# A change to a kernel

A Trainium2 kernel in Tile for eight cores. Each change is traced through the code before it is run; then its result is given, and at the end why.

## The inputs

From the reference program:

~~~python
D_MODEL = 2048
BATCH = 1
SEQ = 256
DEPTH = 1
GRID_W = 64
CTX_LEN = 256
GLA_HEADS = 8
GLA_DK = 64
GLA_DV = 128
GLA_RANK = 16
GLA_TAU = 16.0
GLA_CHUNK = 64
DIFF_HEADS = 8
DIFF_DQK = 64
DIFF_DV = 128
D_FF = 5632
CONV_W = 3
Q_BLOCK = 128
ROPE_THETA = 10000.0
EPS = 1e-6
GLA_QK = GLA_HEADS * GLA_DK
GLA_V = GLA_HEADS * GLA_DV
DIFF_QK = DIFF_HEADS * 2 * DIFF_DQK
DIFF_V = DIFF_HEADS * DIFF_DV
IN_SIZES = [GLA_QK, GLA_QK, GLA_V, GLA_V, GLA_RANK, GLA_RANK, DIFF_QK, DIFF_QK, DIFF_V]
D_IN = sum(IN_SIZES)
IN_OFFSETS = [int(v) for v in np.cumsum(IN_SIZES)[:-1]]
kernel_name = "hybrid_gla_diffattn_convffn_dit_block"
~~~

The reference program's inputs, by name, type and shape, before any split over the cores:

~~~text
x: bfloat16 [1, 256, 2048]
c: bfloat16 [1, 2048]
ctx: bfloat16 [1, 256, 2048]
c_ctx: bfloat16 [2048]
w_ada: bfloat16 [1, 2048, 12288]
b_ada: bfloat16 [1, 12288]
norm1_w: bfloat16 [1, 2048]
w_in: bfloat16 [1, 2048, 6176]
w_a_up_f: bfloat16 [1, 16, 512]
b_a_f: bfloat16 [1, 512]
w_a_up_b: bfloat16 [1, 16, 512]
b_a_b: bfloat16 [1, 512]
gla_onorm_w: bfloat16 [1, 128]
diff_qnorm_w: bfloat16 [1, 64]
diff_knorm_w: bfloat16 [1, 64]
lambda_q1: bfloat16 [1, 64]
lambda_k1: bfloat16 [1, 64]
lambda_q2: bfloat16 [1, 64]
lambda_k2: bfloat16 [1, 64]
diff_onorm_w: bfloat16 [1, 128]
w_proj_gla: bfloat16 [1, 1024, 2048]
w_proj_diff: bfloat16 [1, 1024, 2048]
w_gate: bfloat16 [1, 2048, 4096]
b_gate: bfloat16 [1, 4096]
w_out: bfloat16 [1, 2048, 2048]
norm2_w: bfloat16 [1, 2048]
w_up: bfloat16 [1, 2048, 11264]
conv_w: bfloat16 [1, 3, 11264]
conv_b: bfloat16 [1, 11264]
w_down: bfloat16 [1, 5632, 2048]
~~~

## The kernel

This version passes the check below.

~~~python
import math
import numpy as np
import concourse.bass as bass
from concourse import mybir
bf = mybir.dt.bfloat16
f32 = mybir.dt.float32
f16 = mybir.dt.float16
AF = mybir.ActivationFunctionType
OP = mybir.AluOpType
AX = mybir.AxisListType
EPS = 1e-6
D = 2048
LN8 = math.log(0.125)
UP, WG, WP, WO, WIA, WIB, XT, LO, HX, HC, ADA, QK = 0, 45056, 61440, 69632, 77824, 94208, 103424, 119808, 136192, 144448, 152704, 169088
U2 = 32768
def input_shard_spec():
    return {}
def _consts():
    import ml_dtypes
    bfl = ml_dtypes.bfloat16
    ident = np.eye(128, dtype=np.float32)
    rot = np.zeros((128, 128), np.float32)
    for m in range(128):
        if m % 32 < 16:
            rot[m + 16, m] = -1.0
        else:
            rot[m - 16, m] = 1.0
    inv = 10000.0 ** (-np.arange(16, dtype=np.float64) / 16)
    pos = np.arange(256)
    ang = np.zeros((128, 256))
    for p in range(128):
        d = p % 64
        t = (pos // 64) if d < 32 else (pos % 64)
        ang[p] = t * inv[d % 16]
    cf = np.concatenate([rot, np.cos(ang), np.sin(ang)], axis=1).astype(np.float16)
    blk = np.zeros((128, 128), np.float32)
    blk[:64, :64] = 1
    blk[64:, 64:] = 1
    msk = np.zeros((128, 8, 128), np.float32)
    i = np.arange(128)
    for n, m in enumerate([64, 32, 16, 8, 4, 2, 1]):
        msk[:, n, :] = (i[:, None] // (2 * m) == i[None, :] // (2 * m))
    msk[:, 7, :] = 0.25 * np.eye(128)
    cb = np.concatenate([ident, blk, msk.reshape(128, 1024)], axis=1).astype(bfl)
    return cf, cb
def kernel(tc, ins, outs):
    nc = tc.nc
    G = [list(range(8))]
    pid = nc.partition_id()
    V, S, P, T = nc.vector, nc.scalar, nc.gpsimd, nc.tensor
    cf_np, cb_np = _consts()
    cf_d = nc.inline_tensor(cf_np, name="cst_f16")
    cb_d = nc.inline_tensor(cb_np, name="cst_bf16")
    from contextlib import ExitStack
    es = ExitStack()
    big = es.enter_context(tc.sbuf_pool(name="big", bufs=1))
    psp = es.enter_context(tc.psum_pool(name="ps", bufs=1))
    sm = es.enter_context(tc.sbuf_pool(name="sm", bufs=1))
    def B(name, shape, dt, off):
        return big.tile(shape, dt, name=name, offset=off)
    def t(name, shape, dt):
        return sm.tile(shape, dt, name=name)
    NB = {"p": 2, "a": 2, "g": 2, "t": 1, "f": 1}
    def ps(name, shape, dt=f32, tag="a"):
        return psp.tile(shape, dt, name=name, tag=tag, bufs=NB[tag])
    def act(out, in_, func, **kw):
        S.activation(out, in_, func, **kw)
    def inv1p(out, in_):
        act(out, in_, AF.Ln, bias=1.0)
        act(out, out, AF.Exp, scale=-1.0)
    def rms_(out, in_, n):
        act(out, in_, AF.Ln, scale=1.0 / n, bias=epsT[0:in_.shape[0], :])
        return S.activation(out, out, AF.Exp, scale=-0.5)
    S.preload_act_table_set("natural_log_exp_and_others")
    dq_ = nc.sync
    wdep = mybir.DependencyInfo(mybir.DependencyClass.Sync, mybir.DependencyReason.DATA)
    ndep = mybir.DependencyInfo(mybir.DependencyClass.NoSync, mybir.DependencyReason.DATA)
    chain = []
    def order_after(inst, prev):
        tc.add_manual_dep(inst.ins, prev.ins.name, ndep, reason="issue order on one engine")
    def wload(out, in_, win=3, after=None):
        i_ = dq_.dma_start(out=out, in_=in_).ins
        if after is not None:
            tc.add_manual_dep(i_, after.name, wdep, reason="keep the queues free for an exchange")
        elif len(chain) >= win:
            tc.add_manual_dep(i_, chain[-win].name, wdep, reason="bound the number of weight loads in flight")
        chain.append(i_)
    xs = B("xs", [64, D], bf, HX)
    dq_.dma_start(out=xs[0:32, :], in_=ins["ctx"][0, bass.ds(pid * 32, 32), :])
    dq_.dma_start(out=xs[32:64, :], in_=ins["x"][0, bass.ds(pid * 32, 32), :])
    identb_t = t("identb", [128, 256], bf)
    S.dma_start(out=identb_t[:], in_=cb_d[:, 0:256])
    identb, blkb = identb_t[:, 0:128], identb_t[:, 128:256]
    svc = t("svc", [32, 128], bf)
    S.dma_start(out=svc[0:16, :], in_=ins["c"][0, :].rearrange("(r q) -> r q", q=128))
    S.dma_start(out=svc[16:32, :], in_=ins["c_ctx"][:].rearrange("(r q) -> r q", q=128))
    sv0 = t("sv0", [16, 128], bf)
    S.dma_start(out=sv0[0:12, :], in_=ins["b_ada"][0].rearrange("(j m) -> j m", j=6)[:, bass.ds(pid * 256, 256)].rearrange("j (r q) -> j r q", q=128))
    S.dma_start(out=sv0[12:14, :], in_=ins["norm1_w"][0, bass.ds(pid * 256, 256)].rearrange("(r q) -> r q", q=128))
    for rr, nm in ((14, "diff_knorm_w"), (15, "diff_qnorm_w")):
        P.dma_start(out=sv0[rr:rr + 1, :].rearrange("p (a b) -> p a b", a=2), in_=ins[nm][0:1, :].unsqueeze(1).to_broadcast([1, 2, 64]))
    epsT = t("epsT", [128, 1], f32)
    P.memset(epsT[:], EPS)
    onesb_t = t("onesb", [128, 128], bf)
    P.memset(onesb_t[:], 1.0)
    onesf_t = t("onesf", [128, 128], f32)
    P.memset(onesf_t[:], 1.0)
    onesb, onesf = onesb_t[:], onesf_t[:]
    wadav = ins["w_ada"][0].rearrange("(k p) n -> p k n", p=128)
    ada0 = B("ada0", [128, 16, 2, 256], bf, ADA)
    for kq in range(2):
        for j in range(2):
            wload(ada0[:, kq * 8:kq * 8 + 8, j, :], wadav[:, kq * 8:kq * 8 + 8, bass.ds(j * 2048 + pid * 256, 256)], win=4)
    winv = ins["w_in"][0].rearrange("(k p) n -> p k n", p=128)
    wiB = B("wiB", [128, 16, 288], bf, WIB)
    wiA = B("wiA", [128, 16, 512], bf, WIA)
    cb = t("cb", [128, 1024], bf)
    cf = t("cf", [128, 128 + 512], f16)
    def load_wa(j, base):
        for hk in range(2):
            wload(wiA[:, hk * 8:hk * 8 + 8, j * 128:j * 128 + 128], winv[:, hk * 8:hk * 8 + 8, bass.ds(base + pid * 128, 128)])
    wload(wiA[:, 0:8, 128:256], winv[:, 0:8, bass.ds(3104 + 1024 + pid * 128, 128)], win=8)
    sv = t("sv", [128, 128], bf)
    V.memset(sv[:], 0.0)
    sv2 = t("sv2", [128, 128], bf)
    V.memset(sv2[:], 0.0)
    R_BADA, R_N1, R_N2, R_BG, R_BA, R_GON, R_DON, R_QN, R_KN = 0, 12, 14, 16, 20, 21, 22, 15, 14
    R_CB, R_CW, R_CBT, R_CWT = 0, 10, 40, 41
    cps = ps("cps", [128, 32], bf, tag="t")
    T.transpose(cps[:, 0:32], svc[:], identb[0:32, 0:32])
    cT = t("cT", [128, 32], f32)
    ce = t("ce", [128, 32], f32)
    V.tensor_copy(out=cT[:], in_=cps[:])
    cea = S.activation(ce[:], cT[:], AF.Exp, scale=-1.0)
    V.tensor_scalar(ce[:], ce[:], 1.0, None, OP.add)
    V.reciprocal(ce[:], ce[:])
    V.tensor_mul(cT[:, 0:32], cT[:, 0:32], ce[:])
    c4 = t("c4", [128, 16, 4], bf)
    for i in range(2):
        V.tensor_copy(out=c4[:, :, 2 * i], in_=cT[:, 16 * i:16 * i + 16])
        c4i = V.tensor_sub(c4[:, :, 2 * i + 1], cT[:, 16 * i:16 * i + 16], c4[:, :, 2 * i])
    sqj = B("sqj", [64, D], bf, HX + 4096)
    ssx = t("ssx", [64, 1], f32)
    act(sqj[:], xs[:], AF.Square, accum_out=ssx[:])
    rst = t("rst", [64, 1], f32)
    order_after(cea, rms_(rst[:], ssx[:], D))
    dgr = t("dgr", [64, 64], f16)
    V.tensor_scalar(dgr[:], identb[0:64, 0:64], rst[:], None, OP.mult)
    xTm = B("xTm", [128, 2, 16, 32], f16, HC + 1024)
    xtp = [ps("xtp", [128, 8, 64]) for i in range(2)]
    for k in range(16):
        xtl = T.matmul(xtp[k // 8][:, k % 8, :], lhsT=xs[:, k * 128:k * 128 + 128], rhs=dgr[:], start=True, stop=True)
    for i in range(2):
        (V.tensor_copy if i == 0 else S.copy)(out=xTm[:, 1, i * 8:i * 8 + 8, :], in_=xtp[i][:, :, 32:64])
    for i in range(2):
        xtc_ = (V.tensor_copy if i == 0 else S.copy)(out=xTm[:, 0, i * 8:i * 8 + 8, :], in_=xtp[i][:, :, 0:32])
        if i == 0:
            xtc = xtc_
    xT = [B(f"xT{i}", [128, 8, 16, 32], f16, XT + 8192 * i) for i in range(2)]
    AB = t("AB", [128, 8, 2, 2, 2], f32)
    cps0 = ps("cps0", [128, 16], bf, tag="f")
    order_after(T.transpose(cps0[:], sv0[:], identb[0:16, 0:16]), xtl)
    svt0_ = t("svt0", [128, 16], f32)
    svt0 = svt0_[:]
    order_after(V.tensor_copy(out=svt0, in_=cps0[:]), xtc)
    nb0 = t("nb0", [128, 2], f32)
    V.tensor_scalar(nb0[:], svt0[:, 2:4], 1.0, None, OP.add)
    ev, mms = [], []
    def ada_mm(w, cols, n, name, tag="t"):
        p_ = ps(name, [128, 2, n], tag=tag)
        for h in range(2):
            for k in range(16):
                mms.append(T.matmul(p_[:, h, :], lhsT=w[:, k, h * 128:h * 128 + 128], rhs=c4[:, k, cols], start=(k == 0), stop=(k == 15)))
        return ada_ev(p_, n, name)
    def ada_ev(p_, n, name):
        s_ = t(name + "s", [128, 2, n], f32)
        if n == 2:
            i_ = V.tensor_copy(out=s_[:], in_=p_[:])
            order_after(i_, mgi)
        else:
            for h in range(2):
                i_ = V.tensor_copy(out=s_[:, h, :], in_=p_[h][:])
        ev.append(i_.ins)
        return s_
    a0p = [[ps(f"a0_{j}", [128, 4], tag="p"), ps(f"a0_{j}", [128, 4], tag="tf"[j])] for j in range(2)]
    for kq in range(2):
        for j in range(2):
            for h in range(2):
                for k in range(kq * 8, kq * 8 + 8):
                    mms.append(T.matmul(a0p[j][h][:], lhsT=ada0[:, k, j, h * 128:h * 128 + 128], rhs=c4[:, k, :], start=(k == 0), stop=(k == 15)))
    ABm = t("ABm", [128, 2, 2, 2], f32)
    for j in range(2):
        s_ = ada_ev(a0p[j], 4, f"a0_{j}")
        s4 = s_[:].rearrange("p h (c l) -> p c h l", l=2)
        o_ = ABm[:, 1 - j, :, :]
        V.tensor_add(o_, s4[:, :, :, 0], s4[:, :, :, 1])
        V.tensor_add(o_, o_, (nb0[:] if j == 1 else svt0[:, 0:2]).unsqueeze(1).to_broadcast([128, 2, 2]))
    abm = V.tensor_mul(ABm[:, 0, :, :], ABm[:, 0, :, :], svt0[:, 12:14].unsqueeze(1).to_broadcast([128, 2, 2]))
    wload(wiA[:, 8:16, 128:256], winv[:, 8:16, bass.ds(3104 + 1024 + pid * 128, 128)], after=abm.ins)
    wload(wiB[:, :, 64:128], winv[:, :, bass.ds(512 + pid * 64, 64)], after=abm.ins)
    wload(wiB[:, :, 128:160], winv[:, :, 3072:3104], after=abm.ins)
    with tc.collective(replica_groups=G, shared_outs=[xT[1][:], AB[:]], sems=2) as c:
        sx, sab = c.sems
        ix = c.remote_dma_broadcast_einops(xT[1][:].rearrange("p r k t -> p r (k t)"), xTm[:, 1, :, :].rearrange("p k t -> p (k t)"), remote_sem=sx, repeat="R p f -> S p R f")
        iab = c.remote_dma_broadcast_einops(AB[:].rearrange("p r a c h -> p r (a c h)"), ABm[:].rearrange("p a c h -> p (a c h)"), remote_sem=sab, repeat="R p f -> S p R f")
        c.wait_inc(sx, ix, acquire=[xT[1][:]])
        c.wait_inc(sab, iab, acquire=[AB[:]])
    with tc.collective(replica_groups=G, shared_outs=[xT[0][:]], sems=1) as c:
        (sc_,) = c.sems
        ic = c.remote_dma_broadcast_einops(xT[0][:].rearrange("p r k t -> p r (k t)"), xTm[:, 0, :, :].rearrange("p k t -> p (k t)"), remote_sem=sc_, repeat="R p f -> S p R f")
        c.wait_inc(sc_, ic, acquire=[xT[0][:]])
    msk = cb[:]
    dq_.dma_start(out=cf[:], in_=cf_d[:, :])
    q = dq_
    q.dma_start(out=sv[R_N2:R_N2 + 2, :], in_=ins["norm2_w"][0, bass.ds(pid * 256, 256)].rearrange("(r q) -> r q", q=128))
    q.dma_start(out=sv[R_BG:R_BG + 4, :], in_=ins["b_gate"][0].rearrange("(j m) -> j m", j=2)[:, bass.ds(pid * 256, 256)].rearrange("j (r q) -> j r q", q=128))
    for i, nm in enumerate(("b_a_f", "b_a_b")):
        q.dma_start(out=sv[R_BA:R_BA + 1, 64 * i:64 * i + 64], in_=ins[nm][0:1, bass.ds(pid * 64, 64)])
    for rr, nm in ((R_GON, "gla_onorm_w"), (R_DON, "diff_onorm_w")):
        q.dma_start(out=sv[rr:rr + 1, :], in_=ins[nm][0:1, :])
    Wa = t("Wa", [128, 128], bf)
    V.memset(Wa[:], 0.0)
    q.dma_start(out=Wa[64:80, 0:64], in_=ins["w_a_up_f"][0, :, bass.ds(pid * 64, 64)])
    q.dma_start(out=Wa[80:96, 64:128], in_=ins["w_a_up_b"][0, :, bass.ds(pid * 64, 64)])
    load_wa(0, 3104)
    wload(wiB[:, :, 0:64], winv[:, :, bass.ds(pid * 64, 64)])
    load_wa(3, 1024)
    load_wa(2, 3104 + 2048)
    dq_.dma_start(out=cb[:], in_=cb_d[:, 256:1280])
    rotf, cosT, sinT = cf[:, 0:128], cf[:, 128:384], cf[:, 384:640]
    wload(wiB[:, :, 160:288], winv[:, :, bass.ds(2048 + pid * 128, 128)])
    lamb = t("lamb", [128, 4, 64], bf)
    for i, nm in enumerate(("lambda_q1", "lambda_q2", "lambda_k1", "lambda_k2")):
        q.dma_start(out=lamb[:, i, :], in_=ins[nm][0, :].partition_broadcast(128))
    adaj = {}
    def load_ada(j, off, after=None):
        adaj[j] = B(f"ada{j}", [128, 16, 256], bf, off)
        for hk in range(2):
            wload(adaj[j][:, hk * 8:hk * 8 + 8, :], wadav[:, hk * 8:hk * 8 + 8, bass.ds(j * 2048 + pid * 256, 256)], after=after)
    load_ada(2, ADA)
    load_ada(4, ADA + 8192)
    wg = B("wg", [128, 16, 512], bf, WG)
    wgv = ins["w_gate"][0].rearrange("(k p) n -> p k n", p=128)
    for g in range(2):
        for hk in range(2):
            wload(wg[:, hk * 8:hk * 8 + 8, g * 256:g * 256 + 256], wgv[:, hk * 8:hk * 8 + 8, bass.ds(g * 2048 + pid * 256, 256)])
    xo = t("xo", [128, 2, 256], bf)
    dq_.dma_start(out=xo[:], in_=ins["x"][0].rearrange("(a p) n -> p a n", p=128)[:, :, bass.ds(pid * 256, 256)])
    wp = B("wp", [128, 2, 8, 256], bf, WP)
    for i, nm in enumerate(("w_proj_gla", "w_proj_diff")):
        wload(wp[:, i, :, :], ins[nm][0].rearrange("(k p) n -> p k n", p=128)[:, :, bass.ds(pid * 256, 256)])
    qt = B("qt", [128, 8, 256], bf, QK)
    kt = B("kt", [128, 8, 256], bf, QK + 4096)
    P.memset(qt[:], 0.0)
    P.memset(kt[:], 0.0)
    def warm(n, prev, rhs):
        w_ = ps("warm", [128, 512], tag="f")
        for _ in range(n):
            i_ = T.matmul(w_[:], lhsT=identb, rhs=rhs, start=True, stop=True)
            order_after(i_, prev)
            prev = i_
        return prev
    warm(8, mms[-1], qt[:, 0:2, :].rearrange("p a b -> p (a b)"))
    hx = B("hx", [128, 16, 256], f16, HX)
    hc = B("hc", [128, 16, 256], f16, HC)
    last_hi = None
    for ci, h_ in ((0, hx), (1, hc)):
        for k in range(16):
            a_ = AB[:, k // 2, 0, ci, k % 2:k % 2 + 1]
            b_ = AB[:, k // 2, 1, ci, k % 2:k % 2 + 1]
            o_ = h_[:, k, :].rearrange("p (r t) -> p r t", t=32)
            i_ = xT[1 - ci][:, :, k, :]
            if k % 3 != 2 and k % 5 != 4:
                last_hi = V.tensor_scalar(o_, i_, a_, b_, OP.mult, OP.add)
            elif k % 3 != 2:
                P.tensor_scalar(o_, i_, a_, b_, OP.mult, OP.add)
            else:
                act(o_, i_, AF.Identity, scale=a_, bias=b_)
        if ci == 0:
            first_hi = last_hi
    def group(name, w, c0, m, ci, tag="p"):
        p_ = ps(name, [128, 256], tag=tag)
        h_ = (hx, hc)[ci]
        for k in range(16):
            i_ = T.matmul(p_[0:m, :], lhsT=w[:, k, c0:c0 + m], rhs=h_[:, k, :], start=(k == 0), stop=(k == 15))
        gmm.append(i_)
        return p_
    gmm = []
    kr = B("kr", [128, 512], f16, LO)
    qr = B("qr", [128, 256], f16, LO + 1024)
    def qk_norm(n, p_, wcol, out):
        sq = B(f"sq{n}", [128, 256], bf, LO + 1536 + 512 * n)
        act(sq[:], p_[:], AF.Square)
        sp = ps("nsp", [128, 256], tag="f")
        T.matmul(sp[:], lhsT=blkb, rhs=sq[:], start=True, stop=True)
        rq = B(f"rq{n}", [128, 256], f32, LO + 3072 + 1024 * n)
        rms_(rq[:], sp[:], 64)
        V.scalar_tensor_tensor(out=out, in0=p_[:], scalar=svt0[:, wcol:wcol + 1], in1=rq[:], op0=OP.mult, op1=OP.mult)
    def rope(n, src, out):
        rp_ = ps("rotp", [128, 256], tag="f")
        T.matmul(rp_[:], lhsT=rotf, rhs=src, start=True, stop=True)
        t1 = B(f"t1{n}", [128, 256], f32, LO + 6144 + 1024 * n)
        t2 = B(f"t2{n}", [128, 256], f32, LO + 8192 + 1024 * n)
        (P if n == 0 else V).tensor_tensor(out=t1[:], in0=src, in1=cosT, op=OP.mult)
        V.tensor_tensor(out=t2[:], in0=rp_[:], in1=sinT, op=OP.mult)
        V.tensor_add(out, t1[:], t2[:])
    p_dk = group("dk", wiA, 128, 128, 0, "a")
    svp = ps("svp", [128, 128], bf, tag="t")
    order_after(T.transpose(svp[:], sv[:], identb), gmm[-1])
    svt = t("svt", [128, 128], f32)
    order_after(V.tensor_copy(out=svt[:], in_=svp[:]), first_hi)
    dw = t("dw", [128, 1], f32)
    V.tensor_scalar(dw[:], svt[:, R_DON:R_DON + 1], 0.8, None, OP.mult)
    kn = B("kn", [128, 256], f16, LO + 10240)
    qn = B("qn", [128, 256], f16, LO + 10752)
    qk_norm(0, p_dk, R_KN, kn[:])
    rope(0, kn[:], kr[:, 256:512])
    p_k = group("gk", wiB, 64, 96, 0)
    gaT = B("gaT", [128, 2, 256], bf, U2 + 11264)
    S.copy(out=gaT[64:96, 1, :], in_=p_k[64:96, :])
    K2 = B("K2", [128, 256], bf, U2 + 10752)
    V.tensor_copy(out=K2[0:64, :], in_=p_k[0:64, :])
    S.copy(out=K2[64:128, ::-1], in_=p_k[0:64, :])
    p_dkc = group("dkc", wiA, 128, 128, 1, "a")
    qk_norm(2, p_dkc, R_KN, kr[:, 0:256])
    p_kc = group("gkc", wiB, 64, 96, 1)
    S.copy(out=gaT[64:96, 0, :], in_=p_kc[64:96, :])
    K2c = t("K2c", [128, 256], bf)
    V.tensor_copy(out=K2c[0:64, :], in_=p_kc[0:64, :])
    S.copy(out=K2c[64:128, :], in_=p_kc[0:64, :])
    zp = ps("zp", [128, 2, 256], tag="g")
    for g in (1, 0):
        T.matmul(zp[0:64, g, :], lhsT=Wa[64:96, 0:64], rhs=gaT[64:96, g, :], start=True, stop=True)
        T.matmul(zp[64:128, g, :], lhsT=Wa[64:96, 64:128], rhs=gaT[64:96, g, ::-1], start=True, stop=True)
    p_dq = group("dq", wiA, 0, 128, 0, "a")
    qk_norm(1, p_dq, R_QN, qn[:])
    rope(1, qn[:], qr[:])
    p_q = group("gq", wiB, 0, 64, 0)
    Q2 = B("Q2", [128, 256], bf, U2 + 10240)
    V.tensor_copy(out=Q2[0:64, :], in_=p_q[0:64, :])
    S.copy(out=Q2[64:128, ::-1], in_=p_q[0:64, :])
    ba = svt[:, R_BA:R_BA + 1]
    az = B("az", [128, 2, 256], f32, 32768)
    mz = B("mz", [128, 2, 256], f32, 34816)
    beta = t("beta", [128, 2, 256], f32)
    act(az[:], zp[:], AF.Abs, bias=ba)
    V.tensor_scalar(mz[:], zp[:], ba, 0.0, OP.add, OP.min)
    act(az[:], az[:], AF.Exp, scale=-1.0)
    act(az[:], az[:], AF.Ln, bias=1.0)
    for g in (0, 1):
        V.tensor_tensor_scan(beta[:, g, :], mz[:, g, :], az[:, g, :], 0.0, OP.add, OP.subtract)
    bc, bx = beta[:, 0, :], beta[:, 1, :]
    bend = t("bend", [128, 1], f32)
    V.tensor_scalar(bend[:], bc[:, 255:256], 1.0 / 16, None, OP.mult)
    Fc = t("Fc", [128, 256], bf)
    act(Fc[0:64, :], bc[0:64, :], AF.Exp, scale=-1.0 / 16, bias=bend[0:64, :])
    act(Fc[64:128, ::-1], bc[64:128, :], AF.Exp, scale=-1.0 / 16, bias=bend[64:128, :])
    kcT = t("kcT", [128, 256], bf)
    V.tensor_mul(kcT[:], K2c[:], Fc[:])
    kcp = ps("kcp", [128, 2, 128], bf, tag="t")
    for i in range(2):
        T.transpose(kcp[:, i, :], kcT[:, i * 128:i * 128 + 128], identb)
    kcs = t("kcs", [128, 2, 128], bf)
    V.tensor_copy(out=kcs[:], in_=kcp[:])
    lnc = t("lnc", [128, 1], f32)
    V.memset(lnc[:], LN8)
    E0 = t("E0", [128, 256], bf)
    act(E0[:], bx, AF.Exp, scale=1.0 / 16, bias=lnc[:])
    qxp = t("qxp", [128, 256], bf)
    V.tensor_mul(qxp[0:64, :], Q2[0:64, :], E0[0:64, :])
    V.tensor_mul(qxp[64:128, ::-1], Q2[64:128, :], E0[64:128, :])
    Dl = B("Dl", [128, 8, 2, 128], f32, 103424)
    Fl = B("Fl", [128, 2, 8, 128], bf, 111616)
    for l in range(8):
        m = 128 >> l
        nb = 256 // (2 * m)
        src = bx.rearrange("p (n h m) -> p n h m", h=2, m=m)
        dst = Dl[:, l, :, :].rearrange("p h (n m) -> p n h m", m=m)
        for h in range(2):
            (V if l < 4 else P).tensor_tensor(out=dst[:, :, h, :], in0=src[:, :, h, :], in1=src[:, :, 1, 0:1].to_broadcast([128, nb, m]), op=OP.subtract)
    act(Fl[:, 0, :, :], Dl[:, :, 0, :], AF.Exp, scale=-1.0 / 16)
    act(Fl[:, 1, :, :], Dl[:, :, 1, :], AF.Exp, scale=1.0 / 16, bias=lnc[:])
    for l in range(8):
        m = 128 >> l
        def vw(a, h):
            return a.rearrange("p (n h m) -> p n h m", h=2, m=m)[:, :, h, :]
        for r0, st_ in ((0, 1), (64, -1)):
            lqt = V.tensor_tensor(out=vw(qt[r0:r0 + 64, l, ::st_], 1), in0=vw(Q2[r0:r0 + 64, :], 1),
                            in1=Fl[r0:r0 + 64, 1, l, :].rearrange("p (n m) -> p n m", m=m), op=OP.mult)
            (P if l < 4 else V).tensor_tensor(out=vw(kt[r0:r0 + 64, l, ::st_], 0), in0=vw(K2[r0:r0 + 64, :], 0),
                            in1=Fl[r0:r0 + 64, 0, l, :].rearrange("p (n m) -> p n m", m=m), op=OP.mult)
    yab = t("yab", [128, 2, 256], bf)
    def onorm(op_, name):
        osq = B(name + "sq", [128, 256], bf, U2 + (2048 if name == "d" else 2560))
        act(osq[:], op_[:], AF.Square)
        sp_ = ps(name + "sp", [128, 256], tag="a" if name == "d" else "g")
        T.matmul(sp_[:], lhsT=onesb, rhs=osq[:], start=True, stop=True)
        rr = B(name + "rr", [128, 256], f32, U2 + (0 if name == "d" else 1024))
        rms_(rr[:], sp_[:], 128)
        return rr
    lp = t("lp", [128, 2, 64], f32)
    order_after(V.tensor_mul(lp[:], lamb[:, 0:2, :], lamb[:, 2:4, :]), lqt)
    le = t("le", [128, 2], f32)
    V.tensor_reduce(out=le[:], in_=lp[:], axis=AX.X, op=OP.add)
    act(le[:], le[:], AF.Exp)
    nlam = t("nlam", [128, 1], f32)
    V.tensor_sub(nlam[:], le[:, 1:2], le[:, 0:1])
    V.tensor_scalar(nlam[:], nlam[:], -0.2, None, OP.add)
    Pm = B("Pm", [128, 2, 2, 512], bf, 144448)
    aT = B("aT", [128, 4, 256], bf, 150592)
    for i in range(2):
        sums = t(f"sums{i}", [128, 2], f32)
        for m in range(2):
            sp = ps("sp", [128, 512])
            T.matmul(sp[:], lhsT=qr[m * 64:m * 64 + 64, i * 128:i * 128 + 128], rhs=kr[m * 64:m * 64 + 64, :], start=True, stop=True)
            mx = t(f"mx{i}{m}", [128, 1], f32)
            V.reduce_max(out=mx[:], in_=sp[:], axis=AX.X)
            V.tensor_scalar(mx[:], mx[:], -0.125, None, OP.mult)
            act(Pm[:, i, m, :], sp[:], AF.Exp, scale=0.125, bias=mx[:], accum_out=sums[:, m:m + 1])
        rc = t(f"rc{i}", [128, 2], f32)
        V.reciprocal(rc[:], sums[:])
        V.tensor_mul(rc[:, 1:2], rc[:, 1:2], nlam[:])
        dgs = []
        for m in range(2):
            d_ = B(f"dgs{i}{m}", [128, 128], bf, HC + 4096 + 256 * (2 * i + m))
            V.tensor_scalar(d_[:], identb, rc[:, m:m + 1], None, OP.mult)
            dgs.append(d_)
        ap_ = ps("ap_", [128, 4, 128])
        for n in range(4):
            for m in range(2):
                T.matmul(ap_[:, n, :], lhsT=Pm[:, i, m, n * 128:n * 128 + 128], rhs=dgs[m][:], start=(m == 0), stop=(m == 1))
        S.copy(out=aT[:, :, i * 128:i * 128 + 128], in_=ap_[:])
    vt = t("vt", [128, 4, 256], bf)
    for n in (0, 1, 2, 3):
        p_ = ps("v", [128, 256], tag="p")
        h_ = (hc, hx)[n // 2]
        for k in range(16):
            T.matmul(p_[:], lhsT=h_[:, k, (n % 2) * 128:(n % 2) * 128 + 128], rhs=wiA[:, k, 256:512], start=(k == 0), stop=(k == 15))
        S.copy(out=vt[:, n, :], in_=p_[:])
    dvt, gvt = vt[:, :, 0:128], vt[:, :, 128:256]
    stp = ps("stp", [128, 128], tag="g")
    for i in range(2):
        T.matmul(stp[:], lhsT=kcs[:, i, :], rhs=gvt[:, i, :], start=(i == 0), stop=(i == 1))
    st = t("st", [128, 128], bf)
    S.copy(out=st[:], in_=stp[:])
    Smm = B("Smm", [128, 2, 8, 128], bf, 115712)
    def rev(ap3, i):
        hi_ = 255 - i * 128
        lo_ = hi_ - 128
        return slice(hi_, lo_ if lo_ >= 0 else None, -1)
    for i in range(2):
        f_ = slice(i * 128, i * 128 + 128)
        b_ = rev(None, i)
        for hh in range(2):
            sc = ps("sc", [128, 4, 128], tag="g")
            for n in range(4):
                l = 1 + hh * 4 + n
                if l < 8:
                    T.matmul(sc[:, n, :], lhsT=kt[:, l, f_], rhs=qt[:, l, f_], start=True, stop=True)
                else:
                    T.matmul(sc[:, n, :], lhsT=K2[0:64, f_], rhs=Q2[0:64, f_], start=True, stop=True)
            V.tensor_tensor(out=Smm[:, i, hh * 4:hh * 4 + 4, :].rearrange("p a b -> p (a b)"), in0=sc[:].rearrange("p a b -> p (a b)"),
                            in1=msk[:, hh * 512:hh * 512 + 512], op=OP.mult)
    xc = ps("xc", [128, 2, 128], tag="g")
    T.matmul(xc[:, 0, :], lhsT=kt[:, 0, 0:128], rhs=qt[:, 0, 128:256], start=True, stop=True)
    T.matmul(xc[:, 1, :], lhsT=kt[:, 0, 128:256], rhs=qt[:, 0, 0:128], start=True, stop=True)
    Xc = t("Xc", [128, 2, 128], bf)
    S.copy(out=Xc[:], in_=xc[:])
    og = ps("og", [128, 256], tag="g")
    for i in range(2):
        f_ = slice(i * 128, i * 128 + 128)
        o_ = og[:, f_]
        T.matmul(o_, lhsT=st[:], rhs=qxp[:, f_], start=True, stop=False)
        T.matmul(o_, lhsT=gvt[:, 3 - i, :], rhs=Xc[:, 1 - i, :], start=False, stop=False)
        for l in range(8):
            T.matmul(o_, lhsT=gvt[:, 2 + i, :], rhs=Smm[:, i, l, :], start=False, stop=(l == 7))
    p_gr = group("gr", wiB, 160, 128, 0)
    egr = B("egr", [128, 256], f32, U2 + 5120)
    act(egr[:], p_gr[:], AF.Exp, scale=-1.0)
    inv1p(egr[:], egr[:])
    Gg = B("Gg", [128, 256], f32, U2 + 6144)
    V.tensor_mul(Gg[:], p_gr[:], egr[:])
    od = ps("od", [128, 256])
    for n in range(4):
        T.matmul(od[:], lhsT=dvt[:, n, :], rhs=aT[:, n, :], start=(n == 0), stop=(n == 3))
    rd = onorm(od, "d")
    yabd = V.scalar_tensor_tensor(out=yab[:, 1, :], in0=od[:], scalar=dw[:], in1=rd[:], op0=OP.mult, op1=OP.mult)
    rg = onorm(og, "g")
    V.tensor_mul(rg[:], rg[:], og[:])
    V.scalar_tensor_tensor(out=yab[:, 0, :], in0=rg[:], scalar=svt[:, R_GON:R_GON + 1], in1=Gg[:], op0=OP.mult, op1=OP.mult)
    gt = B("gt", [128, 4, 256], f32, 119808)
    for j in range(4):
        p_ = group(f"gate{j}", wg, j * 128, 128, 0, tag="p")
        nb_ = t(f"nb{j}", [128, 1], f32)
        V.tensor_scalar(nb_[:], svt[:, R_BG + j:R_BG + j + 1], -1.0, None, OP.mult)
        act(gt[:, j, :], p_[:], AF.Exp, scale=-1.0, bias=nb_[:])
        inv1p(gt[:, j, :], gt[:, j, :])
    wo = B("wo", [128, 16, 256], bf, WO)
    wov = ins["w_out"][0].rearrange("(k p) n -> p k n", p=128)
    for hk in range(2):
        wload(wo[:, hk * 8:hk * 8 + 8, :], wov[:, hk * 8:hk * 8 + 8, bass.ds(pid * 256, 256)], after=yabd.ins if hk else None)
    load_ada(3, HC, after=yabd.ins)
    cbv = ins["conv_b"][0].rearrange("(g m) -> g m", g=2)
    cwv = ins["conv_w"][0].rearrange("j (g m) -> (j g) m", g=2)
    for v_, r_, n in ((cbv, R_CB, 2), (cwv, R_CW, 6)):
        q.dma_start(out=sv2[r_:r_ + 2 * n, :], in_=v_[:, bass.ds(pid * 704 + 416, 256)].rearrange("a (r q) -> r a q", q=128))
        q.dma_start(out=sv2[r_ + 2 * n:r_ + 3 * n, 0:32], in_=v_[:, bass.ds(pid * 704 + 672, 32)])
        q.dma_start(out=sv2[r_ + 2 * n:r_ + 3 * n, 32:128], in_=v_[:, bass.ds(pid * 704, 96)])
        q.dma_start(out=sv2[r_ + 3 * n:r_ + 5 * n, :], in_=v_[:, bass.ds(pid * 704 + 96, 256)].rearrange("a (r q) -> r a q", q=128))
    for g in range(2):
        q.dma_start(out=sv2[R_CBT:R_CBT + 1, 64 * g:64 * g + 64], in_=ins["conv_b"][0:1, bass.ds(g * 5632 + pid * 704 + 352, 64)])
        q.dma_start(out=sv2[R_CWT:R_CWT + 3, 64 * g:64 * g + 64], in_=ins["conv_w"][0, :, bass.ds(g * 5632 + pid * 704 + 352, 64)])
    upv = ins["w_up"][0].rearrange("(k p) n -> p k n", p=128)
    up = B("up", [128, 16, 1408], bf, UP)
    def load_up(part, hk, after=None):
        for d_, src, w_ in (((0, 416, 288), (704, 5632 + 352, 352)), ((288, 0, 416), (1056, 5632, 352)))[part]:
            wload(up[:, hk * 8:hk * 8 + 8, d_:d_ + w_], upv[:, hk * 8:hk * 8 + 8, bass.ds(src + pid * 704, w_)], after=after)
    yall = [B(f"yall{i}", [128, 8, 256], bf, XT + 4096 * i) for i in range(2)]
    with tc.collective(replica_groups=G, shared_outs=[yall[0][:], yall[1][:]], sems=2) as c:
        incs = [c.remote_dma_broadcast_einops(yall[i][:], yab[:, i, :], remote_sem=c.sems[i], repeat="R p f -> S p R f") for i in range(2)]
        for i in range(2):
            c.wait_inc(c.sems[i], incs[i], acquire=[yall[i][:]])
    mg = [B(f"mg{h}", [128, 256], bf, LO + 12288 + 512 * h) for h in range(2)]
    pj = {}
    for h in range(2):
        for ty in range(2):
            pj[ty, h] = ps("pj", [128, 256], tag="gp"[ty])
            for k in range(8):
                lpj = T.matmul(pj[ty, h][:], lhsT=wp[:, ty, k, h * 128:h * 128 + 128], rhs=yall[ty][:, k, :], start=(k == 0), stop=(k == 7))
            mt = B(f"mt{ty}{h}", [128, 256], f32, LO + 8192 + 1024 * (ty * 2 + h))
            V.tensor_mul(mt[:], pj[ty, h][:], gt[:, ty * 2 + h, :])
            pj[ty, h] = mt
        mgi = V.tensor_add(mg[h][:], pj[0, h][:], pj[1, h][:])
    for hk in range(2):
        load_up(0, hk, after=mgi.ins)
    ad = {}
    def ada_vec(j):
        s_ = ada_mm(adaj[j], slice(0, 2), 2, f"ad{j}")
        ad[j] = t(f"adv{j}", [128, 2], f32)
        V.tensor_add(ad[j][:], s_[:, :, 0], s_[:, :, 1])
        V.tensor_add(ad[j][:], ad[j][:], svt0[:, 2 * j:2 * j + 2])
    m0 = len(mms)
    ada_vec(2)
    order_after(mms[m0], lpj)
    ada_vec(4)
    svp2 = ps("svp2", [128, 128], bf, tag="t")
    T.transpose(svp2[:], sv2[:], identb)
    svt2 = t("svt2", [128, 128], f32)
    V.tensor_copy(out=svt2[:], in_=svp2[:])
    A2 = t("A2", [128, 2], f32)
    V.scalar_tensor_tensor(out=A2[:], in0=ad[4][:], scalar=1.0, in1=svt[:, R_N2:R_N2 + 2], op0=OP.add, op1=OP.mult)
    xop = ps("xop", [128, 2, 256], bf, tag="t")
    for h in range(2):
        for i in range(2):
            T.transpose(xop[:, h, i * 128:i * 128 + 128], xo[:, i, h * 128:h * 128 + 128], identb)
    xoT = t("xoT", [128, 2, 256], bf)
    S.copy(out=xoT[:], in_=xop[:])
    idf = t("idf", [128, 128], f32)
    P.tensor_copy(out=idf[:], in_=identb)
    mall = [B(f"mall{h}", [128, 8, 256], bf, QK + 4096 * h) for h in range(2)]
    with tc.collective(replica_groups=G, shared_outs=[mall[0][:], mall[1][:]], sems=2) as c:
        incs = [c.remote_dma_broadcast_einops(mall[h][:], mg[h][:], remote_sem=c.sems[h], repeat="R p f -> S p R f") for h in range(2)]
        for h in range(2):
            c.wait_inc(c.sems[h], incs[h], acquire=[mall[h][:]])
    xn = t("xn", [128, 2, 256], f32)
    yp = [t(f"yp{h}", [128, 258], bf) for h in range(2)]
    xsq = B("xsq", [128, 2, 256], bf, LO + 13312)
    wop = [ps("wop", [128, 256], tag="p") for h in range(2)]
    for part in range(2):
        if part:
            ada_vec(3)
        for h in range(2):
            for r_ in range(8):
                lwo = T.matmul(wop[h][:], lhsT=wo[:, 2 * r_ + part, h * 128:h * 128 + 128], rhs=mall[part][:, r_, :],
                         start=(part == 0 and r_ == 0), stop=(part == 1 and r_ == 7))
    ypi = []
    for h in range(2):
        V.scalar_tensor_tensor(out=xn[:, h, :], in0=wop[h][:], scalar=ad[2][:, h:h + 1], in1=xoT[:, h, :], op0=OP.mult, op1=OP.add)
        act(xsq[:, h, :], xn[:, h, :], AF.Square)
        V.tensor_copy(out=yp[h][:, 256:257], in_=ad[3][:, h:h + 1])
        V.tensor_sub(yp[h][:, 257:258], ad[3][:, h:h + 1], yp[h][:, 256:257])
        ypi.append(V.tensor_scalar(yp[h][:, 0:256], xn[:, h, :], A2[:, h:h + 1], None, OP.mult).ins)
    s2p = ps("s2p", [128, 2], tag="t")
    for i in range(2):
        for h in range(2):
            T.matmul(s2p[:, i:i + 1], lhsT=xsq[:, h, i * 128:i * 128 + 128], rhs=onesb[:, 0:1], start=(h == 0), stop=(h == 1))
    s2 = t("s2", [128, 2], f32)
    V.tensor_copy(out=s2[:], in_=s2p[:])
    yg = [B(f"yg{h}", [128, 8, 258], bf, HX + 4128 * h) for h in range(2)]
    s2all = t("s2all", [128, 8, 2], f32)
    with tc.collective(replica_groups=G, shared_outs=[yg[0][:], yg[1][:], s2all[:]], sems=3) as c:
        incs = [c.remote_dma_broadcast_einops(d_[:], s_, remote_sem=c.sems[n], repeat="R p f -> S p R f")
                for n, (d_, s_) in enumerate(((yg[0], yp[0][:]), (yg[1], yp[1][:]), (s2all, s2[:])))]
        for n, d_ in enumerate((yg[0], yg[1], s2all)):
            c.wait_inc(c.sems[n], incs[n], acquire=[d_[:]])
    warm(8, lwo, cb[:, 0:512])
    for hk in range(2):
        load_up(1, hk, after=ypi[1])
    wdv = ins["w_down"][0].rearrange("(r f) n -> f r n", f=704)
    wd = []
    for i in range(6):
        m = 128 if i < 5 else 64
        w_ = B(f"wd{i}", [m, 8, 256], bf, WIA + 4096 * i)
        for p0, p1, c0 in ((0, 32, 672), (32, 128, 0)) if i == 2 else ((0, m, (416, 544, 0, 96, 224, 352)[i]),):
            wload(w_[p0:p1], wdv[c0:c0 + p1 - p0, :, bass.ds(pid * 256, 256)])
        wd.append(w_)
    load_ada(5, ADA + 8192)
    FT = XT + 8192
    acs, ga = [], [B(f"gat{i}", [128 if i < 5 else 64, 8, 256], bf, WG + 4096 * i) for i in range(6)]
    def up_mm(p_, i, g, part):
        for r_ in range(8):
            k = 2 * r_ + part
            c_ = g * 768 + i * 128 if i < 5 else 640
            l_ = up[:, k, c_:c_ + 128]
            T.matmul(p_[:], lhsT=l_, rhs=yg[part][:, r_, :], start=(part == 0 and r_ == 0), stop=(part == 1 and r_ == 7))
    upp = {}
    for i in range(2):
        for g in range(2):
            upp[i, g] = ps("upp", [128, 258], tag="pg"[g])
            up_mm(upp[i, g], i, g, 0)
    sa = t("sa", [128, 2], f32)
    V.tensor_reduce(out=sa[:], in_=s2all[:].rearrange("p r t -> p t r"), axis=AX.X, op=OP.add)
    act(sa[:], sa[:], AF.Ln, scale=1.0 / D, bias=epsT[:])
    act(sa[:], sa[:], AF.Exp, scale=-0.5)
    dg2 = B("dg2", [128, 2, 128], f32, FT + 20160)
    for i in range(2):
        V.tensor_scalar(dg2[:, i, :], identb, sa[:, i:i + 1], None, OP.mult)
    r2p = ps("r2p", [128, 256])
    T.matmul(r2p[:], lhsT=onesf, rhs=dg2[:].rearrange("p a b -> p (a b)"), start=True, stop=True)
    r2R = B("r2R", [128, 256], f32, FT + 19136)
    r2c = S.copy(out=r2R[:], in_=r2p[:])
    order_after(S.preload_act_table_set("silu_and_others"), r2c)
    def conv(p_, i, g):
        if i < 5:
            cbc = svt2[:, R_CB + 2 * i + g:R_CB + 2 * i + g + 1]
            cw = [svt2[:, R_CW + i * 6 + j * 2 + g:R_CW + i * 6 + j * 2 + g + 1] for j in range(3)]
        else:
            cbc = svt2[:, R_CBT:R_CBT + 1]
            cw = [svt2[:, R_CWT + j:R_CWT + j + 1] for j in range(3)]
        u = big.tile([128, 258], bf, name="u", tag="u", bufs=3, offset=FT)
        sc = big.tile([128, 3], f32, name="scol", tag="scol", bufs=3, offset=FT + 1632)
        V.tensor_reduce(out=sc[:, 0:1], in_=p_[:, 256:258], axis=AX.X, op=OP.add)
        V.tensor_mul(u[:, 1:257], p_[:, 0:256], r2R[:])
        V.tensor_scalar(u[:, 0:258:257], sc[:, 0:1].to_broadcast([128, 2]), -1.0, None, OP.mult)
        P.tensor_add(sc[:, 1:2], cw[0], cw[1])
        P.tensor_add(sc[:, 1:2], sc[:, 1:2], cw[2])
        V.scalar_tensor_tensor(out=sc[:, 2:3], in0=sc[:, 0:1], scalar=sc[:, 1:2], in1=cbc, op0=OP.mult, op1=OP.add)
        a1 = big.tile([128, 256], f32, name="a1", tag="a1", bufs=3, offset=FT + 1728)
        a2 = big.tile([128, 256], f32, name="a2", tag="a2", bufs=4, offset=FT + 4800)
        act(a1[:], u[:, 1:257], AF.Identity, scale=cw[1], bias=sc[:, 2:3])
        V.scalar_tensor_tensor(out=a1[:], in0=u[:, 0:256], scalar=cw[0], in1=a1[:], op0=OP.mult, op1=OP.add)
        V.scalar_tensor_tensor(out=a2[:], in0=u[:, 2:258], scalar=cw[2], in1=a1[:], op0=OP.mult, op1=OP.add)
        return a2
    for i in range(6):
        ac = B(f"ac{i}", [128 if i < 5 else 64, 256], bf, FT + 10944 + 512 * i)
        res = []
        for g in range(2 if i < 5 else 1):
            if (i, g) not in upp:
                upp[i, g] = ps("upp", [128, 258], tag="pg"[g])
                up_mm(upp[i, g], i, g, 0)
            up_mm(upp[i, g], i, g, 1)
            res.append(conv(upp[i, g], i, g))
        sg = big.tile([128, 256], f32, name="sg", tag="sg", bufs=2, offset=FT + 8896)
        if i < 5:
            act(sg[:], res[0][:], AF.Silu)
            V.tensor_mul(ac[:], sg[:], res[1][:])
        else:
            act(sg[64:128, :], res[0][0:64, :], AF.Silu)
            V.tensor_mul(ac[:], sg[64:128, :], res[0][64:128, :])
        acs.append(ac)
    with tc.collective(replica_groups=G, shared_outs=[g_[:] for g_ in ga], sems=6) as c:
        incs = [c.remote_dma_broadcast_einops(ga[i][:], acs[i][:], remote_sem=c.sems[i], repeat="R p f -> S p R f") for i in range(6)]
        for i in range(6):
            c.wait_inc(c.sems[i], incs[i], acquire=[ga[i][:]])
    xnp = ps("xnp", [128, 2, 256])
    for i in range(2):
        for h in range(2):
            T.transpose(xnp[:, i, h * 128:h * 128 + 128], xn[:, h, i * 128:i * 128 + 128], idf[:])
    xnt = B("xnt", [128, 2, 256], f32, FT + 17088)
    S.copy(out=xnt[:], in_=xnp[:])
    ada_vec(5)
    dg5 = B("dg5", [128, 2, 128], f32, FT + 22208)
    for h in range(2):
        V.tensor_scalar(dg5[:, h, :], identb, ad[5][:, h:h + 1], None, OP.mult)
    g2q = ps("g2q", [128, 256], tag="f")
    T.matmul(g2q[:], lhsT=onesf, rhs=dg5[:].rearrange("p a b -> p (a b)"), start=True, stop=True)
    g2b = B("g2b", [128, 256], f32, FT + 21184)
    S.copy(out=g2b[:], in_=g2q[:])
    fin = [B(f"fin{i}", [128, 256], bf, FT + 16064 + 512 * i) for i in range(2)]
    fall = [B(f"fall{i}", [128, 8, 256], bf, HC + 128 + 4096 * i) for i in range(2)]
    for tt in range(2):
        dp = ps("dn", [128, 256])
        for i in range(6):
            for rr in range(8):
                T.matmul(dp[:], lhsT=ga[i][:, rr, tt * 128:tt * 128 + 128], rhs=wd[i][:, rr, :],
                         start=(i == 0 and rr == 0), stop=(i == 5 and rr == 7))
        f1 = B(f"f1{tt}", [128, 256], f32, FT + 14016 + 1024 * tt)
        V.tensor_mul(f1[:], dp[:], g2b[:])
        V.tensor_add(fin[tt][:], f1[:], xnt[:, tt, :])
    with tc.collective(replica_groups=G, shared_outs=[fall[0][:], fall[1][:]], sems=2) as c:
        incs = [c.remote_dma_broadcast_einops(fall[i][:], fin[i][:], remote_sem=c.sems[i], repeat="R p f -> S p R f") for i in range(2)]
        for i in range(2):
            c.wait_inc(c.sems[i], incs[i], acquire=[fall[i][:]])
    ov = outs[0][0].rearrange("(a p) (r n) -> p a r n", p=128, r=8)
    for tt in range(2):
        (nc.sync, nc.scalar)[tt].dma_start(out=ov[:, tt, :, :], in_=fall[tt][:])
    es.close()
~~~

## The check

Each version is built for the chip and then run in the instruction-level simulator with its race detector on. The run must end, and the outputs must be finite and agree with the reference within bounds. A version can fail by a data race, a semaphore race, a deadlock, NaN or inf, wrong values, a read of memory that it has not written, or a refusal by the build. The simulator fills memory that was never written with NaN and refuses most reads of bytes that still belong to an earlier tile. Tile gives a tile its slot at its first write; tiles of one tag take their slots in the order in which the code first writes them, while other ready work may be reordered; a deadlock over slots is found when the kernel is built.

## Change 1, to the kernel above

~~~diff
--- before.py
+++ after.py
@@ -249,6 +249,17 @@
     wp = B("wp", [128, 2, 8, 256], bf, WP)
     for i, nm in enumerate(("w_proj_gla", "w_proj_diff")):
         wload(wp[:, i, :, :], ins[nm][0].rearrange("(k p) n -> p k n", p=128)[:, :, bass.ds(pid * 256, 256)])
+    wo = B("wo", [128, 16, 256], bf, WO)
+    wov = ins["w_out"][0].rearrange("(k p) n -> p k n", p=128)
+    wload(wo[:, 0:8, :], wov[:, 0:8, bass.ds(pid * 256, 256)])
+    upv = ins["w_up"][0].rearrange("(k p) n -> p k n", p=128)
+    up = {}
+    def load_up(part, hk, after=None):
+        for d_, src, w_ in (((0, 416, 288), (704, 5632 + 352, 352)), ((288, 0, 416), (1056, 5632, 352)))[part]:
+            if hk not in up:
+                up[hk] = B(f"up{hk}", [128, 8, 1408], bf, UP + 22528 * hk)
+            wload(up[hk][:, :, d_:d_ + w_], upv[:, hk * 8:hk * 8 + 8, bass.ds(src + pid * 704, w_)], after=after)
+    load_up(0, 0)
     qt = B("qt", [128, 8, 256], bf, QK)
     kt = B("kt", [128, 8, 256], bf, QK + 4096)
     P.memset(qt[:], 0.0)
@@ -283,6 +294,8 @@
         h_ = (hx, hc)[ci]
         for k in range(16):
             i_ = T.matmul(p_[0:m, :], lhsT=w[:, k, c0:c0 + m], rhs=h_[:, k, :], start=(k == 0), stop=(k == 15))
+            if k == 0 and 0 < len(gmm) < 6:
+                order_after(i_, gmm[-1])
         gmm.append(i_)
         return p_
     gmm = []
@@ -495,10 +508,7 @@
         V.tensor_scalar(nb_[:], svt[:, R_BG + j:R_BG + j + 1], -1.0, None, OP.mult)
         act(gt[:, j, :], p_[:], AF.Exp, scale=-1.0, bias=nb_[:])
         inv1p(gt[:, j, :], gt[:, j, :])
-    wo = B("wo", [128, 16, 256], bf, WO)
-    wov = ins["w_out"][0].rearrange("(k p) n -> p k n", p=128)
-    for hk in range(2):
-        wload(wo[:, hk * 8:hk * 8 + 8, :], wov[:, hk * 8:hk * 8 + 8, bass.ds(pid * 256, 256)], after=yabd.ins if hk else None)
+    wload(wo[:, 8:16, :], wov[:, 8:16, bass.ds(pid * 256, 256)], after=yabd.ins)
     load_ada(3, HC, after=yabd.ins)
     cbv = ins["conv_b"][0].rearrange("(g m) -> g m", g=2)
     cwv = ins["conv_w"][0].rearrange("j (g m) -> (j g) m", g=2)
@@ -510,11 +520,6 @@
     for g in range(2):
         q.dma_start(out=sv2[R_CBT:R_CBT + 1, 64 * g:64 * g + 64], in_=ins["conv_b"][0:1, bass.ds(g * 5632 + pid * 704 + 352, 64)])
         q.dma_start(out=sv2[R_CWT:R_CWT + 3, 64 * g:64 * g + 64], in_=ins["conv_w"][0, :, bass.ds(g * 5632 + pid * 704 + 352, 64)])
-    upv = ins["w_up"][0].rearrange("(k p) n -> p k n", p=128)
-    up = B("up", [128, 16, 1408], bf, UP)
-    def load_up(part, hk, after=None):
-        for d_, src, w_ in (((0, 416, 288), (704, 5632 + 352, 352)), ((288, 0, 416), (1056, 5632, 352)))[part]:
-            wload(up[:, hk * 8:hk * 8 + 8, d_:d_ + w_], upv[:, hk * 8:hk * 8 + 8, bass.ds(src + pid * 704, w_)], after=after)
     yall = [B(f"yall{i}", [128, 8, 256], bf, XT + 4096 * i) for i in range(2)]
     with tc.collective(replica_groups=G, shared_outs=[yall[0][:], yall[1][:]], sems=2) as c:
         incs = [c.remote_dma_broadcast_einops(yall[i][:], yab[:, i, :], remote_sem=c.sems[i], repeat="R p f -> S p R f") for i in range(2)]
@@ -531,28 +536,25 @@
             V.tensor_mul(mt[:], pj[ty, h][:], gt[:, ty * 2 + h, :])
             pj[ty, h] = mt
         mgi = V.tensor_add(mg[h][:], pj[0, h][:], pj[1, h][:])
-    for hk in range(2):
-        load_up(0, hk, after=mgi.ins)
     ad = {}
-    def ada_vec(j):
-        s_ = ada_mm(adaj[j], slice(0, 2), 2, f"ad{j}")
+    def ada_vec(j, tag="t"):
+        s_ = ada_mm(adaj[j], slice(0, 2), 2, f"ad{j}", tag)
         ad[j] = t(f"adv{j}", [128, 2], f32)
         V.tensor_add(ad[j][:], s_[:, :, 0], s_[:, :, 1])
         V.tensor_add(ad[j][:], ad[j][:], svt0[:, 2 * j:2 * j + 2])
     m0 = len(mms)
     ada_vec(2)
     order_after(mms[m0], lpj)
-    ada_vec(4)
-    svp2 = ps("svp2", [128, 128], bf, tag="t")
-    T.transpose(svp2[:], sv2[:], identb)
-    svt2 = t("svt2", [128, 128], f32)
-    V.tensor_copy(out=svt2[:], in_=svp2[:])
+    ada_vec(4, "f")
+    load_ada(5, ADA, after=mgi.ins)
+    load_up(0, 1, after=mgi.ins)
     A2 = t("A2", [128, 2], f32)
     V.scalar_tensor_tensor(out=A2[:], in0=ad[4][:], scalar=1.0, in1=svt[:, R_N2:R_N2 + 2], op0=OP.add, op1=OP.mult)
-    xop = ps("xop", [128, 2, 256], bf, tag="t")
+    xop = ps("xop", [128, 2, 256], bf)
     for h in range(2):
         for i in range(2):
-            T.transpose(xop[:, h, i * 128:i * 128 + 128], xo[:, i, h * 128:h * 128 + 128], identb)
+            xl = T.transpose(xop[:, h, i * 128:i * 128 + 128], xo[:, i, h * 128:h * 128 + 128], identb)
+            order_after(xl, lpj)
     xoT = t("xoT", [128, 2, 256], bf)
     S.copy(out=xoT[:], in_=xop[:])
     idf = t("idf", [128, 128], f32)
@@ -565,10 +567,13 @@
     xn = t("xn", [128, 2, 256], f32)
     yp = [t(f"yp{h}", [128, 258], bf) for h in range(2)]
     xsq = B("xsq", [128, 2, 256], bf, LO + 13312)
+    warm(3, xl, cb[:, 0:512])
     wop = [ps("wop", [128, 256], tag="p") for h in range(2)]
     for part in range(2):
         if part:
+            m0 = len(mms)
             ada_vec(3)
+            order_after(mms[m0], lwo)
         for h in range(2):
             for r_ in range(8):
                 lwo = T.matmul(wop[h][:], lhsT=wo[:, 2 * r_ + part, h * 128:h * 128 + 128], rhs=mall[part][:, r_, :],
@@ -580,6 +585,10 @@
         V.tensor_copy(out=yp[h][:, 256:257], in_=ad[3][:, h:h + 1])
         V.tensor_sub(yp[h][:, 257:258], ad[3][:, h:h + 1], yp[h][:, 256:257])
         ypi.append(V.tensor_scalar(yp[h][:, 0:256], xn[:, h, :], A2[:, h:h + 1], None, OP.mult).ins)
+    svp2 = ps("svp2", [128, 128], bf, tag="t")
+    order_after(T.transpose(svp2[:], sv2[:], identb), lwo)
+    svt2 = t("svt2", [128, 128], f32)
+    V.tensor_copy(out=svt2[:], in_=svp2[:])
     s2p = ps("s2p", [128, 2], tag="t")
     for i in range(2):
         for h in range(2):
@@ -604,14 +613,13 @@
         for p0, p1, c0 in ((0, 32, 672), (32, 128, 0)) if i == 2 else ((0, m, (416, 544, 0, 96, 224, 352)[i]),):
             wload(w_[p0:p1], wdv[c0:c0 + p1 - p0, :, bass.ds(pid * 256, 256)])
         wd.append(w_)
-    load_ada(5, ADA + 8192)
     FT = XT + 8192
     acs, ga = [], [B(f"gat{i}", [128 if i < 5 else 64, 8, 256], bf, WG + 4096 * i) for i in range(6)]
     def up_mm(p_, i, g, part):
         for r_ in range(8):
             k = 2 * r_ + part
             c_ = g * 768 + i * 128 if i < 5 else 640
-            l_ = up[:, k, c_:c_ + 128]
+            l_ = up[k // 8][:, k % 8, c_:c_ + 128]
             T.matmul(p_[:], lhsT=l_, rhs=yg[part][:, r_, :], start=(part == 0 and r_ == 0), stop=(part == 1 and r_ == 7))
     upp = {}
     for i in range(2):
~~~

### Trace

1. Hunks in order.
 - H1: `wo` (WO, first half) and part 0 of the first half of `w_up` load early. `up` becomes a dict of two tiles, `up0` at 0 and `up1` at 22528.
 - H2: PE order edges between the first six `group` calls.
 - H3: only the second half of `wo` stays at its old place.
 - H4: the old `up` block goes.
 - H5: `ada_vec` gains a tag. `ad4` moves to PSUM tag "f". `ada5` moves from ADA+8192 to ADA and loads earlier. `load_up(0, 1)` stays behind `mgi`. `svp2` leaves this place. `xop` moves to tag "a" with edges after `lpj`.
 - H6: `warm(3, xl, cb[:, 0:512])`, and `ada_vec(3)` ordered after `lwo`.
 - H7: `svp2` is placed after the `yp` writes.
 - H8: the old `load_ada(5, ADA + 8192)` goes, and `up_mm` indexes `up[k // 8][:, k % 8, ...]`.

2. H1, the bytes of `wo`. It is 16*256*2 = 8192 bytes at 69632..77824. `wp` is 2*8*256*2 = 8192 bytes at 61440..69632, and `wiA` starts at 77824. Later, `gat5` ends at 45056+24576 = 69632. Nothing overlaps, so the early load needs no release. The loads cover k 0..7 (H1) and 8..15 (H3), all 16 slices that `wo[:, 2 * r_ + part, ...]` reads.

3. H1, the bytes of `up`. Each half is 8*1408*2 = 22528 bytes: `up0` 0..22528 and `up1` 22528..45056. Does the early write of `up0` hit a live temporary? The low temporaries start at 32768: `az` 32768, `mz` 34816, the `U2` tiles 32768 to 44032+1024 = 45056 (`gaT` the last). All lie in `up1`, none in `up0`.

4. `up1` gets its first write in `load_up(0, 1, after=mgi.ins)`, since `if hk not in up` creates it at that call. The readers of the `U2` tiles (`zp`, Q2/K2 products, `egr`, `Gg`, `rd`, `rg`) all stand earlier in the code and feed `yab`, so the slot's release covers them. The old single tile had the same bytes; now only the half without temporaries is early.

5. Coverage of `up`. Part 0 fills columns 0..288 and 704..1056; part 1 fills 288..704 and 1056..1408: 288+352+416+352 = 1408. Trips are (0,0) early, (0,1) after `mgi`, and (1,0), (1,1) after `ypi[1]`. In `up_mm`, k = 0 gives up[0][:,0], k = 7 (part 1, r_ = 3) gives up[0][:,7], k = 8 gives up[1][:,0], k = 15 gives up[1][:,7]. Columns reach 768+4*128+128 = 1408. Every byte is written under the name that is read.

6. The sync queue. Early loads wait through `chain[-3]` on earlier loads only. Those wait at most on `abm`, an earlier instruction. No new load waits on later compute.

7. H2. `len(gmm)` is 0 for dk, then 1..5 for gk, dkc, gkc, dq, gq; gr (6) is free. Each edge points from the previous group's last matmul to the next group's first. Can it close a cycle with slots? dq is the third "a" tile and needs dk's slot, released by `qk_norm(0)`, whose `nsp` matmul depends on dk only and can issue before dq. gq is the third "p" tile of these and needs gk's slot, released by copies that depend on gk only.

8. One place needs reordering against code order: `Pm` lies at 144448, the start of `hc`, while the later `v` matmuls still read `hc`. So `v` must run before the `Pm` write. `v` uses tag "p" after gq, and the H2 edges stop at gq. gq needs neither `Pm` nor any attention result. The reordering remains available.

9. H5, tag "t". From kcp on, the first writes are now kcp, ad2, ad3, svp2, s2p, ad5. ad2 is freed by its V copy, ordered after `mgi`. ad3's matmul comes after `lwo` of part 0, which is already bound when part is 1. svp2's edge names `lwo` of part 1, and its copy frees the bank for s2p. All edges go forward.

10. H5, tag "f". The order is the rotp of `rope(1)`, ad4, warm(3), warm(8), g2q. ad4 has no edge after `lpj`, so its matmuls may run early and hold "f" until `mgi`. Does anything before `mgi` need "f" then? The `nsp` and `rotp` tiles come earlier in code order, and their first writes precede ad4's. The `onorm` tiles use "a" and "g". Nobody is blocked. The two sums of ad4 share one bank: h = 1's start clears bits after h = 0 is complete and leaves data, as the Trainium skill's PSUM page states.

11. H5, `xop`: 2*256 bf16 is 1024 bytes per partition, inside one bank, with bf16 input and output as before. The two "a" slots held `od` and `dsp`, both read before `yab` is ready. The next "a" tile is `r2p`, after `S.copy(out=xoT...)`. `lpj` and `xl` are both PE instructions, and `xl` is bound at the last transpose.

12. H6, `warm`: identb and `cb[:, 0:512]` are bf16, the latter 128 by 512, and the output fills one 2 KiB bank. `cb` was loaded in full long before. Its first matmul waits for ad4's copy; that copy waits for `mgi`, which depends on `pj` matmuls ahead of `xl`. There is no cycle.

13. H7: who reads `svt2` before its new write? `A2` uses `svt[:, R_N2...]`, not `svt2`; the first reader is `conv`. The sv2 loads and memset precede.

14. H5/H8, `ada5` at 152704..160896. The first write must wait for `ada2`'s readers: `ada_vec(2)` stands above and reads k = 0..15, h = 0, 1. `ada2`'s matmuls wait on `lpj` and bank "t", not on any later load. `adaj[5]` is bound before `ada_vec(5)`.

15. Does another tile reach ADA later? `fall1` starts at 144448+128+4096 = 148672 and ends at 152768, 64 bytes past ADA. It now overlaps the live `ada5`, where it earlier met only the dead `ada2`. Can a peer write there while `ada_vec(5)` still reads? `fall` is listed in `shared_outs`, and a collective's ready signal is what the peers wait for. That signal must follow the release of the older tiles under `fall`, just as `gat` lies over `wg`. `ada_vec(5)` stands before the collective in the code, so its matmuls are among the awaited accessors.

16. Could that ready signal wait for ever? The matmuls of `ada_vec(5)` need only the `ada5` load, bank "t" after s2p, and `c4`. None depends on the `fall` exchange. The only cost is a later ready signal.

17. Space: the highest offset is unchanged, PSUM keeps 8 banks, and no tag count changes.

18. Weighing: no step left a fault standing. The riskiest new access is the `ada5` read under `fall1`'s last 64 bytes, closed by `shared_outs=[fall[0][:], fall[1][:]]` standing after `ada_vec(5)`. Next is the early `up0` write, closed by the split at 22528 against temporaries from 32768. The forecast is a pass.

Verdict before the run: it passes the check (chance of passing: 86 in 100).

### Result

The version passed the check.

## Why change 1 passed

A near version deadlocked:

~~~text
concourse.bass_interp.DeadlockException: Deadlock detected!
Tile gq_532 (needed by I-533, InstMatmult from kernel.py::294) is waiting for a slot of tag 'p' of pool 'ps' (bufs=2); all of that tag's slots are held by gk_427, gkc_474.
Tile gaT_444 (needed by I-445, InstTensorCopy from kernel.py::331) is waiting for a slot of tag 'offset=44032 bytes=1024 bufs=1 align_bytes=32' of pool 'big' (bufs=1); live tiles on the bytes of that tag's free slots: up_335.
Tile Pm_641 (needed by I-649, InstActivation from kernel.py::67) is waiting for a slot of tag 'offset=144448 bytes=4096 bufs=1 align_bytes=32' of pool 'big' (bufs=1); live tiles on the bytes of that tag's free slots: hc_352.
[cut]
~~~

From that version to this one:

~~~diff
--- before.py
+++ after.py
@@ -254,8 +254,10 @@
     wload(wo[:, 0:8, :], wov[:, 0:8, bass.ds(pid * 256, 256)])
     upv = ins["w_up"][0].rearrange("(k p) n -> p k n", p=128)
-    up = B("up", [128, 16, 1408], bf, UP)
+    up = {}
     def load_up(part, hk, after=None):
         for d_, src, w_ in (((0, 416, 288), (704, 5632 + 352, 352)), ((288, 0, 416), (1056, 5632, 352)))[part]:
-            wload(up[:, hk * 8:hk * 8 + 8, d_:d_ + w_], upv[:, hk * 8:hk * 8 + 8, bass.ds(src + pid * 704, w_)], after=after)
+            if hk not in up:
+                up[hk] = B(f"up{hk}", [128, 8, 1408], bf, UP + 22528 * hk)
+            wload(up[hk][:, :, d_:d_ + w_], upv[:, hk * 8:hk * 8 + 8, bass.ds(src + pid * 704, w_)], after=after)
     load_up(0, 0)
     qt = B("qt", [128, 8, 256], bf, QK)
@@ -618,5 +620,5 @@
             k = 2 * r_ + part
             c_ = g * 768 + i * 128 if i < 5 else 640
-            l_ = up[:, k, c_:c_ + 128]
+            l_ = up[k // 8][:, k % 8, c_:c_ + 128]
             T.matmul(p_[:], lhsT=l_, rhs=yg[part][:, r_, :], start=(part == 0 and r_ == 0), stop=(part == 1 and r_ == 7))
     upp = {}
~~~

The easiest place to break is the early `load_up(0, 0)`. In Tile a tile holds its bytes from its first write to its last reader, and the last readers of the `up` weights are the late `up_mm` matmuls. `up[hk] = B(f"up{hk}", [128, 8, 1408], bf, UP + 22528 * hk)` makes the early claim only 8*1408*2 = 22528 bytes, 0 to 22528. The temporaries from `az` at 32768 to `gaT` ending at 45056 stay outside it. `up1`, which covers them, is first written by `load_up(0, 1, after=mgi.ins)`, after their readers.

The near version declared one `[128, 16, 1408]` tile, 45056 bytes, so the same early write claimed 0 to 45056. Its message says `gaT_444` waits at offset 44032 for bytes held by live `up_335`. `S.copy(out=gaT[64:96, 1, :], in_=p_k[64:96, :])` then cannot run, so `gk_427` keeps its "p" slot; `gkc_474` also has a copy into `gaT`. `gq_532` finds both slots held. `Pm_641` waits for `hc_352`, likely because the `v` matmuls reading `hc` use tag "p" after `gq`. `up` is read only downstream of these, which closes the cycle.

The slot rule comes from the stated check and the message; the offsets come from the code. Tile found the cycle at build, so no program existed. The pass settles nothing about the chip.

The trace in hindsight. The forecast was right. Steps 3 and 4 decided it: `up0` ends at 22528, below 32768, and `up1` is first written after `mgi`.

Step 7 is false in "released by copies that depend on gk only". Those copies write `gaT` at 44032 and `K2` at 43520, so they also need those bytes free. The near version held `gk_427` exactly while `gaT_444` waited for `up_335`. Here the bytes are free, so the conclusion stands.

Step 18 ranked the 64 bytes of `fall1` over `ada5` first. That sum recounts: 152768 - 152704 = 64. The near run instead points at the `up` split. Step 15's order of the ready signal rested on builder behaviour that is not printed; the pass agrees with it in the simulator.

To carry over. When a load into a fixed-offset tile is moved earlier, take the whole tile's byte range, not just the slice loaded, and check that no tile on those bytes must live between the moved tile's first write and its last reader. Count the destination bytes of the copies that free a PSUM slot as well.
